# Token order inside each 128-token tile changed from (i, b) to (b, i), across the x loads, scan input staging, pooling, S5 readout and output store

A Trainium2 kernel in Tile, reviewed for correctness before it was run.

## The reference

~~~python
import math
import jax, jax.numpy as jnp
from jax import lax
import numpy as np
D_MODEL = 1024
BATCH = 1
SEQ = 1024
DEPTH = 1
GRID_W = 64
CTX_LEN = 256
D_SSM = D_MODEL // 2
SSM_GROUP_CH = 16
SSM_GROUPS = D_SSM // SSM_GROUP_CH
SSM_STATE = 64
D_POOL = D_MODEL // 2
POOL_WINDOWS = (2, 4, 8, 16)
POOL_GROUP_CH = D_POOL // len(POOL_WINDOWS)
FFN_HIDDEN = ((8 * D_MODEL // 3 + 255) // 256) * 256
RMS_EPS = 1e-6
DT_MIN = 1e-3
DT_MAX = 1e-1
kernel_name = "hybrid_s5_pool_prefix_dit_block"
def rms_norm(x, g):
    x32 = x.astype(jnp.float32)
    y = x32 * lax.rsqrt(jnp.mean(x32 * x32, axis=-1, keepdims=True) + RMS_EPS)
    return (y * g.astype(jnp.float32)).astype(x.dtype)
def modulate(h, shift, scale):
    return h * (1.0 + scale) + shift
def s5_discretize(a_re, a_im, log_dt, b_re, b_im):
    A = lax.complex(a_re.astype(jnp.float32), a_im.astype(jnp.float32))
    dt = jnp.exp(log_dt.astype(jnp.float32))[:, None]
    a_bar = jnp.exp(A * dt)
    B = lax.complex(b_re.astype(jnp.float32), b_im.astype(jnp.float32))
    b_bar = ((a_bar - 1.0) / A)[..., None] * B
    return a_bar, b_bar
def _lin_rec(e1, e2):
    a1, b1 = e1
    a2, b2 = e2
    return a1 * a2, a2 * b1 + b2
def s5_states(u, a_bar, b_bar, s0, reverse):
    bsz, length, _ = u.shape
    ug = u.astype(jnp.float32).reshape(bsz, length, SSM_GROUPS, SSM_GROUP_CH).astype(jnp.complex64)
    bu = jnp.einsum('gpc,blgc->blgp', b_bar, ug)
    if s0 is not None:
        idx = length - 1 if reverse else 0
        bu = bu.at[:, idx].add(a_bar[None] * s0)
    a = jnp.broadcast_to(a_bar, (1, length) + a_bar.shape)
    _, states = lax.associative_scan(_lin_rec, (a, bu), reverse=reverse, axis=1)
    return states
def s5_readout(u_a, st_f, st_b, c_f, c_b, d_skip, w_glu, b_glu):
    bsz, length, _ = u_a.shape
    y = (jnp.einsum('gcp,blgp->blgc', c_f, st_f) + jnp.einsum('gcp,blgp->blgc', c_b, st_b)).real
    y = y.reshape(bsz, length, D_SSM) + d_skip.astype(jnp.float32) * u_a.astype(jnp.float32)
    y = jax.nn.gelu(y)
    return y * jax.nn.sigmoid(y @ w_glu.astype(jnp.float32) + b_glu.astype(jnp.float32))
def pool_mixer(u, pool_w, pool_scale):
    width = u.shape[2]
    pos = jnp.arange(width)
    u32 = u.astype(jnp.float32)
    cs = jnp.pad(jnp.cumsum(u32, axis=2), ((0, 0), (0, 0), (1, 0), (0, 0)))
    outs = []
    for j, w in enumerate(POOL_WINDOWS):
        sl = slice(j * POOL_GROUP_CH, (j + 1) * POOL_GROUP_CH)
        lo = jnp.clip(pos - w // 2, 0, width - 1)
        hi = jnp.clip(pos + w - 1 - w // 2, 0, width - 1) + 1
        csg = cs[..., sl]
        mean = (csg[:, :, hi] - csg[:, :, lo]) / (hi - lo).astype(jnp.float32)[:, None]
        outs.append((mean - u32[..., sl]) @ pool_w[j].astype(jnp.float32))
    return jnp.concatenate(outs, axis=-1) * pool_scale.astype(jnp.float32)
def hybrid_mixer(proj, st_f, st_b, rows, width, c_f, c_b, s5_d, w_glu, b_glu, pool_w, pool_scale,
                 w_branch_a, w_branch_b, w_out):
    bsz, length, _ = proj.shape
    u_a, u_b, gate_a, gate_b = jnp.split(proj, [D_SSM, D_SSM + D_POOL, D_SSM + D_POOL + D_MODEL], axis=-1)
    y_a = s5_readout(u_a, st_f, st_b, c_f, c_b, s5_d, w_glu, b_glu) @ w_branch_a.astype(jnp.float32)
    y_b = pool_mixer(u_b.reshape(bsz, rows, width, D_POOL), pool_w, pool_scale).reshape(bsz, length, D_POOL)
    y_b = y_b @ w_branch_b.astype(jnp.float32)
    merged = jax.nn.sigmoid(gate_a.astype(jnp.float32)) * y_a + jax.nn.sigmoid(gate_b.astype(jnp.float32)) * y_b
    return (merged @ w_out.astype(jnp.float32)).astype(proj.dtype)
def swiglu(h, w_in, w_out):
    gate, up = jnp.split(h @ w_in, 2, axis=-1)
    return (jax.nn.silu(gate) * up) @ w_out
def setup_inputs(seed: int = 0) -> dict:
    key = jax.random.key(seed)
    ks = jax.random.split(key, 28)
    f32 = jnp.float32
    def nrm(k, shape, scale):
        return jax.random.normal(k, shape, f32) * scale
    G, P, CH = SSM_GROUPS, SSM_STATE, SSM_GROUP_CH
    n_idx = jnp.arange(P, dtype=f32)
    return {
        "x": nrm(ks[0], (BATCH, SEQ, D_MODEL), 1.0),
        "c": nrm(ks[1], (BATCH, D_MODEL), 1.0),
        "ctx": nrm(ks[2], (BATCH, CTX_LEN, D_MODEL), 1.0),
        "c_ctx": nrm(ks[3], (D_MODEL,), 1.0),
        "w_mod": nrm(ks[4], (DEPTH, D_MODEL, 6 * D_MODEL), 0.5 * D_MODEL ** -0.5),
        "b_mod": nrm(ks[5], (DEPTH, 6 * D_MODEL), 0.01),
        "norm1_g": 1.0 + nrm(ks[6], (DEPTH, D_MODEL), 0.05),
        "norm2_g": 1.0 + nrm(ks[7], (DEPTH, D_MODEL), 0.05),
        "w_in": nrm(ks[8], (DEPTH, D_MODEL, D_SSM + D_POOL + 2 * D_MODEL), D_MODEL ** -0.5),
        "s5_a_re": -0.5 + nrm(ks[9], (DEPTH, 2, G, P), 0.01),
        "s5_a_im": math.pi * n_idx + nrm(ks[10], (DEPTH, 2, G, P), 0.01),
        "s5_log_dt": jax.random.uniform(ks[11], (DEPTH, 2, G), f32, math.log(DT_MIN), math.log(DT_MAX)),
        "s5_b_re": nrm(ks[12], (DEPTH, 2, G, P, CH), (2 * CH) ** -0.5),
        "s5_b_im": nrm(ks[13], (DEPTH, 2, G, P, CH), (2 * CH) ** -0.5),
        "s5_c_re": nrm(ks[14], (DEPTH, 2, G, CH, P), (2 * P) ** -0.5),
        "s5_c_im": nrm(ks[15], (DEPTH, 2, G, CH, P), (2 * P) ** -0.5),
        "s5_d": nrm(ks[16], (DEPTH, D_SSM), 0.5),
        "w_glu": nrm(ks[17], (DEPTH, D_SSM, D_SSM), D_SSM ** -0.5),
        "b_glu": nrm(ks[18], (DEPTH, D_SSM), 0.01),
        "pool_w": nrm(ks[19], (DEPTH, len(POOL_WINDOWS), POOL_GROUP_CH, POOL_GROUP_CH), POOL_GROUP_CH ** -0.5),
        "pool_scale": 1.0 + nrm(ks[20], (DEPTH, D_POOL), 0.1),
        "w_branch_a": nrm(ks[21], (DEPTH, D_SSM, D_MODEL), D_SSM ** -0.5),
        "w_branch_b": nrm(ks[22], (DEPTH, D_POOL, D_MODEL), D_POOL ** -0.5),
        "w_out": nrm(ks[23], (DEPTH, D_MODEL, D_MODEL), D_MODEL ** -0.5),
        "w_ffn_in": nrm(ks[24], (DEPTH, D_MODEL, 2 * FFN_HIDDEN), D_MODEL ** -0.5),
        "w_ffn_out": nrm(ks[25], (DEPTH, FFN_HIDDEN, D_MODEL), FFN_HIDDEN ** -0.5),
        "final_norm_g": 1.0 + nrm(ks[26], (D_MODEL,), 0.05),
    }
def reference(x, c, ctx, c_ctx, w_mod, b_mod, norm1_g, norm2_g, w_in, s5_a_re, s5_a_im, s5_log_dt,
              s5_b_re, s5_b_im, s5_c_re, s5_c_im, s5_d, w_glu, b_glu, pool_w, pool_scale,
              w_branch_a, w_branch_b, w_out, w_ffn_in, w_ffn_out, final_norm_g):
    bsz, n_tok, _ = x.shape
    rows = n_tok // GRID_W
    ctx_len = ctx.shape[1]
    for i in range(DEPTH):
        last = i == DEPTH - 1
        mod_x = (jax.nn.silu(c) @ w_mod[i] + b_mod[i])[:, None, :]
        mod_c = (jax.nn.silu(c_ctx) @ w_mod[i] + b_mod[i])[None, None, :]
        sh1, sc1, g1, sh2, sc2, g2 = jnp.split(mod_x, 6, axis=-1)
        csh1, csc1, cg1, csh2, csc2, cg2 = jnp.split(mod_c, 6, axis=-1)
        h = modulate(rms_norm(x, norm1_g[i]), sh1, sc1)
        hc = modulate(rms_norm(ctx, norm1_g[i]), csh1, csc1)
        proj = h @ w_in[i]
        proj_c = hc @ (w_in[i][:, :D_SSM] if last else w_in[i])
        a_f, b_f = s5_discretize(s5_a_re[i, 0], s5_a_im[i, 0], s5_log_dt[i, 0], s5_b_re[i, 0], s5_b_im[i, 0])
        a_b, b_b = s5_discretize(s5_a_re[i, 1], s5_a_im[i, 1], s5_log_dt[i, 1], s5_b_re[i, 1], s5_b_im[i, 1])
        c_f = lax.complex(s5_c_re[i, 0].astype(jnp.float32), s5_c_im[i, 0].astype(jnp.float32))
        c_b = lax.complex(s5_c_re[i, 1].astype(jnp.float32), s5_c_im[i, 1].astype(jnp.float32))
        ua_c = proj_c[..., :D_SSM]
        st_cf = s5_states(ua_c, a_f, b_f, None, False)
        st_cb = s5_states(ua_c, a_b, b_b, None, True)
        st_f = s5_states(proj[..., :D_SSM], a_f, b_f, st_cf[:, -1], False)
        st_b = s5_states(proj[..., :D_SSM], a_b, b_b, st_cb[:, 0], True)
        mixed = hybrid_mixer(proj, st_f, st_b, rows, GRID_W, c_f, c_b, s5_d[i], w_glu[i], b_glu[i],
                             pool_w[i], pool_scale[i], w_branch_a[i], w_branch_b[i], w_out[i])
        x = x + g1 * mixed
        h2 = modulate(rms_norm(x, norm2_g[i]), sh2, sc2)
        x = x + g2 * swiglu(h2, w_ffn_in[i], w_ffn_out[i])
        if not last:
            mixed_c = hybrid_mixer(proj_c, st_cf, st_cb, 1, ctx_len, c_f, c_b, s5_d[i], w_glu[i], b_glu[i],
                                   pool_w[i], pool_scale[i], w_branch_a[i], w_branch_b[i], w_out[i])
            ctx = ctx + cg1 * mixed_c
            hc2 = modulate(rms_norm(ctx, norm2_g[i]), csh2, csc2)
            ctx = ctx + cg2 * swiglu(hc2, w_ffn_in[i], w_ffn_out[i])
    return rms_norm(x, final_norm_g)
_drawn_inputs = setup_inputs
def setup_inputs(seed=0):
    import zlib
    import numpy as np
    out = dict(_drawn_inputs(seed))
    spreads = {}
    factors = {'ctx': 64.0,
     'c_ctx': 64.0,
     'b_mod': 5.765,
     'norm1_g': 6.41,
     'norm2_g': 3.575,
     's5_a_re': 64.0,
     's5_a_im': 64.0,
     's5_log_dt': 64.0,
     's5_b_re': 64.0,
     's5_b_im': 64.0,
     's5_c_re': 64.0,
     's5_c_im': 64.0,
     'w_glu': 8.0,
     'b_glu': 64.0,
     'pool_scale': 3.741}
    for name, (base, spread) in spreads.items():
        noise = np.random.default_rng([zlib.crc32(name.encode()), seed]).standard_normal(out[name].shape)
        drawn = base * np.exp(spread * noise) if base else spread * noise
        out[name] = __import__('jax').numpy.asarray(drawn.astype(out[name].dtype))
    for name, factor in factors.items():
        out[name] = (out[name] * factor).astype(out[name].dtype)
    return out
~~~

## The kernel before

This version passed the check below.

Parts that the change does not touch are left out, as marked.

~~~python
import math
from collections import deque
from contextlib import ExitStack
import numpy as np
import concourse.bass as bass
import concourse.tile as tile
from concourse import mybir
from concourse.masks import make_identity
F32 = mybir.dt.float32
F32R = mybir.dt.float32r
I32 = mybir.dt.int32
AF = mybir.ActivationFunctionType
OP = mybir.AluOpType
D = 1024
FFN = 2816
NB = FFN // 256
EPS = 1e-6
WINDOWS = (2, 4, 8, 16)
MAGIC = 12582912.0
def half_pi_parts():
    parts, rest = [], math.pi / 2
    for _ in range(4):
# ... lines 23 to 103 left out
class FfnWeights:
    OPERAND = {"M1": "A11", "M2": "A12", "M5": "S1", "M7": "S3", "M6": "S2", "M3": "S4", "M4": "A22"}
# ... lines 106 to 128 left out
    def prep(self):
# ... lines 130 to 148 left out
        w = K.wt() if self.extra is None or n % 7 < 5 else self.extra.tile([128, 1024], F32R, name="wtx", bufs=2)
# ... lines 150 to 161 left out
class Down:
# ... lines 163 to 167 left out
    def load(self, n):
        K = self.K
# ... lines 170 to 187 left out
class Kernel:
# ... lines 189 to 193 left out
    def pool(self, name, side="left", bufs=1, space=None):
        kw = {"space": space} if space is not None else {"side": side, "reuse_waits": "tile"}
        return self.tc.tile_pool(name=name, bufs=bufs, **kw)
    def tmp(self):
        return self.const.tile([128, 512], F32, name="tmp", bufs=3)
    def raw(self):
        return self.wp.tile([128, 2048], F32, name="raw", bufs=2)
    def wt(self):
        return self.wp.tile([128, 1024], F32R, name="wt", bufs=5)
    def psum(self):
        return self.ps.tile([128, 512], F32, name="ps")
# ... lines 205 to 212 left out
    def rstds(self, pool, cols, tag):
        nc = self.nc
        v, w, y, t = ([pool.tile([128, 1], F32, name=f"{tag}{x}{i}") for i in range(len(cols))] for x in "vwyt")
# ... lines 216 to 227 left out
    def rstd(self, pool, ss, n, tag, bufs=1, V=None):
        V = V or self.nc.vector
        new = lambda x: pool.tile([128, n], F32, name=tag + x, bufs=bufs)
# ... lines 231 to 251 left out
    def run(self):
        tc, nc, es = self.tc, self.nc, self.es
        self.const = es.enter_context(self.pool("const"))
        self.wp = es.enter_context(self.pool("weights"))
        self.ps = es.enter_context(self.pool("ps", bufs=8, space=bass.MemoryType.PSUM))
        self.dram = es.enter_context(self.pool("scratch", space=bass.MemoryType.DRAM))
        es.enter_context(tc.manual_schedule())
        dr = self.dram
        self.uT = [dr.tile([128, 8, 160], F32, name=f"uT{m}") for m in range(4)]
        self.ETd = [[dr.tile([128, 8, 128], F32, name=f"ETd{m}{d}") for d in range(2)] for m in range(4)]
        self.Fd = [dr.tile([128, 2, 8, 128], F32, name=f"Fd{m}") for m in range(4)]
        self.Md = [dr.tile([128, 8, 2, 128], F32, name=f"Md{m}") for m in range(4)]
        self.yT = [dr.tile([128, 8, 128], F32, name=f"yT{m}") for m in range(4)]
        self.dT = [dr.tile([128, 1024], F32, name=f"dT{j}") for j in range(4)]
        self.gd = dr.tile([2, 1024], F32, name="gd")
        self.x1d = [[dr.tile([128, 512], F32, name=f"x1d{t}{q}") for q in range(2)] for t in range(8)]
        self.b0d = [dr.tile([128, 512], F32, name=f"b0d{k}") for k in range(8)]
        self.opd = {(x, i): dr.tile([128, 512], F32, name=f"{x}d{i}") for i in range(NB)
                    for x in ("A11", "A12", "A22", "S1", "S2", "S3", "S4", "T1", "T2", "T3", "T4")}
        self.sigd = {c: [dr.tile([128, 1024], F32, name=f"sig{c}{m}") for m in range(8)] for c in "ab"}
# ... lines 272 to 307 left out
    def weight_order(self):
        W = self.W8 = Weights(self)
# ... lines 310 to 321 left out
    def load_small(self, sp, i):
# ... lines 323 to 326 left out
        self.rows[i] = sp.tile([sum(n for _, n in srcs), 128], F32, name=f"rows{i}")
# ... lines 328 to 331 left out
        if i == 2:
            self.drow = sp.tile([8, 4, 32], F32, name="drow")
            nc.vector.memset(self.drow, 0.0)
            nc.sync.dma_start(self.drow[:, :, 0:16], self.s5_d[0].rearrange("(u g c) -> u g c", g=4, c=16))
    def constants(self):
        nc, const = self.nc, self.const
        self.ident = const.tile([128, 128], F32, name="ident")
        make_identity(nc, self.ident)
        self.ones = const.tile([128, 128], F32, name="ones")
        nc.vector.memset(self.ones, 1.0)
        self.sgn = const.tile([128, 1], F32, name="sgn")
        nc.vector.memset(self.sgn[0:64], -1.0)
        nc.vector.memset(self.sgn[64:128], 1.0)
        self.nsgn = const.tile([128, 1], F32, name="nsgn")
        nc.vector.memset(self.nsgn[0:64], 1.0)
        nc.vector.memset(self.nsgn[64:128], -1.0)
        self.cols = const.tile([128, 88], F32, name="cols")
        self.eyes = self.bpar.tile([128, 16], F32, name="eyes")
# ... lines 350 to 356 left out
    def columns(self, i):
# ... lines 358 to 365 left out
        else:
            nc.vector.tensor_copy(self.cols[:, at:at + n], p[:, :n])
        if i == 1:
            nc.vector.tensor_scalar(self.cols[:, 24:32], self.cols[:, 24:32], 1.0, None, op0=OP.add)
        if i == 2:
            self.dcol = self.bpar.tile([128, 8], F32, name="dcol")
            nc.vector.tensor_copy(self.dcol, p[:, 96:104])
    def window_sizes(self, sp):
        nc, const = self.nc, self.const
        pos = sp.tile([128, 64], F32, name="pos")
        nc.gpsimd.iota(pos, pattern=[[1, 64]], base=0, channel_multiplier=0,
                       allow_small_or_imprecise_dtypes=True)
        self.inv = const.tile([128, 4, 64], F32, name="inv")
        lo = sp.tile([128, 64], F32, name="plo")
        for j, w in enumerate(WINDOWS):
            o = self.inv[:, j]
            nc.vector.tensor_scalar(lo, pos, float(-(w // 2)), 0.0, op0=OP.add, op1=OP.max)
            nc.vector.tensor_scalar(o, pos, float(w // 2), 64.0, op0=OP.add, op1=OP.min)
            nc.vector.tensor_tensor(o, o, lo, op=OP.subtract)
            nc.vector.reciprocal(o, o)
    def modulate(self, p, w, m, z, dst):
        nc = self.nc
        tmp = self.tmp()
        nc.scalar.activation(tmp[:, :w], p[:, :w], AF.Identity, scale=m[:, 2 + z:3 + z], bias=m[:, z:z + 1])
        nc.scalar.activation(dst[0], tmp[:, :w], AF.Copy)
        nc.vector.tensor_tensor(dst[1], tmp[:, :w], dst[0].bitcast(F32), op=OP.subtract)
    def startup(self, hs):
        nc = self.nc
        st = ExitStack()
        sp = st.enter_context(self.pool("startup", side="right"))
        self.hp = hs.enter_context(self.pool("h"))
        self.h = [self.hp.tile([128, 8, 1024], F32R, name=f"h{i}") for i in range(2)]
        x3 = sp.tile([128, 8, 1024], F32, name="x3")
        def load_x(t):
            src = bass.AP(tensor=self.x.tensor, offset=self.x.offset + t * D,
                          ap=[[8 * D, 8], [64 * D, 16], [1, D]])
            nc.sync.dma_start(x3[:, t], src)
        wm = {}
        def load_mod(kp, i):
            wm[kp, i] = sp.tile([128, 4, 2, 256], F32, name="wm", bufs=3)
            for s in range(2):
                c = s * D + kp * 256
                nc.sync.dma_start(wm[kp, i][:, :, s], self.w_mod[0, i * 512:i * 512 + 512, c:c + 256].rearrange(
                    "(k p) m -> p k m", p=128))
        slabs, slab_raw = {}, {}
        def load_slab(k):
            w = sp.tile([128, 384], F32, name="slab", bufs=3)
            nc.sync.dma_start(w, self.w_in[0, k * 128:k * 128 + 128, 512:896])
            slab_raw[k] = w
        def split_slab(k):
            t = self.wt()
            hi, lo = t[:, 0:384], t[:, 384:768]
            nc.scalar.activation(hi, slab_raw[k], AF.Copy)
            nc.vector.tensor_tensor(lo, slab_raw[k], hi.bitcast(F32), op=OP.subtract)
            slabs[k] = (hi, lo)
        ss = sp.tile([128, 8], F32, name="ss")
        def squares(t, engine=None):
            if engine is None:
                nc.scalar.activation(self.h[1][:, 7], x3[:, t], AF.Square, accum_out=ss[:, t:t + 1])
            else:
                engine.scalar_tensor_tensor(self.h[1][:, 6], x3[:, t], 1.0, x3[:, t], op0=OP.mult, op1=OP.mult,
                                            accum_out=ss[:, t:t + 1])
        rs = {}
        def rstds(*ts):
            rs.update(zip(ts, self.rstds(sp, [ss[:, t:t + 1] for t in ts], f"r{ts[0]}")))
        def scale(t, engine):
            if engine is nc.scalar:
                nc.scalar.activation(x3[:, t], x3[:, t], AF.Copy, scale=rs[t])
            else:
                engine.tensor_scalar(x3[:, t], x3[:, t], rs[t], None, op0=OP.mult)
        self.mods = self.bpar.tile([128, 8, 4], F32, name="mods")
        rows = {}
        def mod_rows(kp):
            rows[kp] = sp.tile([128, 512], F32, name="mrow")
# ... lines 440 to 496 left out
        ccols = sp.tile([128, 8, 32], F32, name="ccols")
# ... lines 498 to 620 left out
    def load_ctx(self):
        nc = self.nc
        self.xc = self.raw().rearrange("p (t d) -> p t d", t=2)
        for t in range(8):
            src = bass.AP(tensor=self.ctx.tensor, offset=self.ctx.offset + t * D,
                          ap=[[8 * D, 8], [64 * D, 4], [1, D]])
            nc.sync.dma_start(self.xc[(t % 4) * 32:(t % 4) * 32 + 32, t // 4], src)
    def square_ctx(self, t):
        if t == 0:
            self.css = self.bpar.tile([128, 2, 2], F32, name="css")
# ... lines 631 to 639 left out
    def input_proj(self):
# ... lines 641 to 643 left out
        new_ut = lambda: sp.tile([128, 8, 160], F32, name="ut")
        ut = new_ut()
        hc = [sp.tile([128, 8, 256], F32R, name=f"hc{i}") for i in range(2)]
        pools = [self.pool_diff(sp, j) for j in range(4)]
        def begin(j, ps):
            next(pools[j])
            pools[j].send(ps)
        def chain(*gens):
            for g in gens:
# ... lines 653 to 659 left out
                    begin(j + 1, self.ub[j + 1])
                yield from pools[j]
        pooling = pool_steps()
        for kt, q in ((6, 1), (7, 0), (7, 1)):
            self.mm_ub(kt, q)
            next(mats)
            self.drain(5)
        begin(0, self.ub[0])
        begin(1, self.ub[1])
        def context():
            for kt in range(8):
                p = self.psum()
                for t in range(2):
                    nc.tensor.transpose(p[:, t * 128:t * 128 + 128], self.xc[:, t, kt * 128:kt * 128 + 128], self.ident)
                self.modulate(p, 256, self.mods[:, kt], 1, [b[:, kt] for b in hc])
                yield
            self.W8.load()
        context = context()
        def side():
            i, budget = 0, 0.0
            while True:
                budget += 1.6
                if budget > 0:
                    budget -= next(mats, 0.0)
                if i % 2:
                    next(pooling, None)
                next(context, None)
                i += 1
                yield
        side = side()
        self.ub.append(self.proj(None, side))
        for m in range(4):
            ps = self.proj(hc, side)
            ut = ut if m == 0 else new_ut()
            for q in range(2):
                nc.scalar.activation(ut[:, 4 - 4 * q:8 - 4 * q, 0:128][:, ::-1],
                                     ps[q].rearrange("p (t n) -> p t n", t=4), AF.Copy)
            nc.scalar.activation(ut[:, :, 128:160][:, ::-1], ps[2][:, :256].rearrange("p (t n) -> p t n", t=8), AF.Copy)
            nc.scalar.dma_start(self.uT[m], ut)
        self.gate("b", 0, 1, side)
        for g in (mats, pooling):
            for _ in g:
                pass
        st.close()
    def proj(self, hc=None, side=None, ahead=1):
        wh, wl = self.W8.take(ahead)
        ps = [self.psum() for _ in range(3 if hc else 2)]
        outs = [ps[0], ps[1]] + ([ps[2][:, :256]] if hc else [])
        for k in range(8):
            acts = [tuple(a[:, k, q * 512:q * 512 + 512] for a in self.h) for q in range(2)]
            if hc:
                acts.append((hc[0][:, k], hc[1][:, k]))
            self.mm3(outs, wh[:, k], wl[:, k], acts, k == 0, k == 7)
            if side:
                next(side, None)
        return ps
    def pool_diff(self, ep, j):
        nc = self.nc
        G = nc.vector
        w = WINDOWS[j]
        ps = yield
        up = ep.tile([128, 80, 16], F32, name="up", bufs=2)
        nc.vector.memset(up[:, 0:8], 0.0)
        nc.vector.memset(up[:, 72:80], 0.0)
        for q in range(2):
            nc.scalar.activation(up[:, 8:72].rearrange("p (i t) b -> p t i b", t=8)[:, 4 * q:4 * q + 4],
                                 ps[q].rearrange("p (t i b) -> p t i b", t=4, b=16), AF.Copy)
        yield
        cur, lo, hi, width = up, 0, 80, 2
        while True:
            a, b = (1, 0) if width == 2 else (width // 4, width // 4)
            s = ep.tile([128, 80, 16], F32, name="s", bufs=3)
            n = hi - b - lo - a
            G.tensor_tensor(s[:, lo + a:lo + a + n], cur[:, lo:lo + n], cur[:, lo + a + b:lo + a + b + n], op=OP.add)
            cur, lo, hi = s, lo + a, hi - b
            yield
            if width == w:
                break
            width *= 2
        d = cur[:, 8:72]
        G.tensor_tensor(d, d, self.inv[:, j, :, None].to_broadcast([128, 64, 16]), op=OP.mult)
        yield
        dn = ep.tile([128, 80, 16], F32, name="s", bufs=3)[:, 0:64].rearrange("p (t i) b -> p t i b", t=8)
        G.tensor_tensor(dn.rearrange("p t i b -> p i t b"), d.rearrange("p (i t) b -> p i t b", t=8),
                        up[:, 8:72].rearrange("p (i t) b -> p i t b", t=8), op=OP.subtract)
        nc.sync.dma_start(self.dT[j], dn.rearrange("p t i b -> p (t i b)"))
        yield
    def s5_load_a(self, sp):
        nc = self.nc
        self.nat = sp.tile([64, 3, 2, 64], F32, name="nat")
        for i, a in enumerate((self.s5_a_re, self.s5_a_im)):
            src = bass.AP(tensor=a.tensor, offset=a.offset, ap=[[64, 64], [0, 2], [1, 64]])
            nc.scalar.dma_start(self.nat[:, i], src)
        ldt = sp.tile([64, 1], F32, name="ldt")
        nc.scalar.dma_start(ldt, self.s5_log_dt[0].rearrange("d (g o) -> (d g) o", o=1))
        nc.vector.tensor_copy(self.nat[:, 2].rearrange("q s p -> q (s p)"), ldt.to_broadcast([64, 128]))
    def s5_trans_a(self):
        nc, par = self.nc, self.bpar
        p = self.psum()
        for i in range(3):
            nc.tensor.transpose(p[:, i * 64:i * 64 + 64], self.nat[:, i].rearrange("q s p -> q (s p)"),
                                self.ident[:64, :64])
        self.aparam = par.tile([128, 3, 64], F32, name="aparam")
        nc.vector.tensor_copy(self.aparam.rearrange("p a b -> p (a b)"), p[:, :192])
    def s5_load_b(self):
        nc = self.nc
        self.nats = {}
        raw = self.raw()
        for i, a in enumerate((self.s5_b_re, self.s5_b_im)):
            nc.sync.dma_start(raw[:64, i * 1024:i * 1024 + 1024], a[0].rearrange("d g p c -> (d g) (p c)"))
        v = raw[:64].rearrange("q (m c) -> q m c", c=16)
        self.nats["b"] = [v[:, :, c] for c in range(16)]
    def s5_load_c(self):
        nc = self.nc
        raw = self.raw()
        v = raw[:64].rearrange("q (c i p) -> q c i p", c=16, i=2)
        for i, a in enumerate((self.s5_c_re, self.s5_c_im)):
            nc.sync.dma_start(v[:, :, i], a[0].rearrange("d g c p -> (d g) c p"))
        self.nats["c"] = [raw[:64, c * 128:c * 128 + 128] for c in range(16)]
    def s5_trans_b(self, kind, hf):
        nc = self.nc
        own, exc = (self.own_exc[kind][:, i, :, hf * 8:hf * 8 + 8] for i in range(2))
        p = self.psum()
        for c in range(8):
            nc.tensor.transpose(p[:, c * 64:c * 64 + 64], self.nats[kind][hf * 8 + c], self.ident[:64, :64])
        v = p.rearrange("p (c q) -> p q c", c=8)
        if kind == "c":
# ... lines 787 to 791 left out
    def s5_bbar(self):
        V = Later(self.queue)
# ... lines 794 to 802 left out
    def s5_discretize_a(self):
        N = 64
        par = self.bpar
        V = Later(self.queue)
        self.own_exc = {k: par.tile([128, 2, 64, 16], F32, name=k + "parts") for k in "bc"}
# ... lines 808 to 891 left out
        Pr = par.tile([128, 64, 9], F32, name="Pr")
        Pi = par.tile([128, 64, 9], F32, name="Pi")
# ... lines 894 to 902 left out
        self.beta = par.tile([128, 2, 64], F32, name="beta")
# ... lines 904 to 918 left out
        self.AR, self.AI = (self.par.tile([128, 9, 64], F32, name=n) for n in ("AR", "AI"))
# ... lines 920 to 938 left out
    def build_e(self, sp):
# ... lines 940 to 942 left out
        for i in range(18):
            if i < 16:
                m, d, hf = i // 4, i // 2 % 2, i % 2
                r = slice(d * 32 + m * 8 + hf * 4, d * 32 + m * 8 + hf * 4 + 4)
                pr, pi = (q[:, r, 0:8] for q in (self.Pr, self.Pi))
                if d == 1:
# ... lines 949 to 955 left out
            if len(before) == 2 or i > 15:
# ... lines 957 to 960 left out
                et = sp.tile([128, 512], F32, name="out", bufs=2)
                nc.scalar.activation(et, p, AF.Copy)
                nc.scalar.dma_start(dst.rearrange("p g q -> p (g q)"), et)
            if i < 16:
                before.append((E, self.ETd[m][d][:, hf * 4:hf * 4 + 4]))
            yield 1.9
    def ef_tiles(self, sp):
        return sp.tile([128, 576], F32, name="ef", bufs=4), sp.tile([128, 576], F32, name="eft", bufs=2)
    def build_f(self, sp):
# ... lines 970 to 974 left out
        def end(u, p):
# ... lines 976 to 978 left out
            nc.vector.scalar_tensor_tensor(o, self.eyes, self.dcol[:, u:u + 1], o, op0=OP.mult, op1=OP.add)
            src = bass.AP(tensor=b.tensor, offset=b.offset, ap=[b.ap[0], [16, 8], [1, 128]])
            nc.sync.dma_start(self.Md[u // 2][:, :, u % 2], src)
        for i in range(19):
            u, d = i // 2, 1 - i % 2
            if i < 16:
                if d == 1:
                    kb[u] = sp.tile([128, 240], F32, name="kb", bufs=2)
# ... lines 987 to 999 left out
            if len(before) == 2 or i > 15 and before:
# ... lines 1001 to 1012 left out
                else:
                    nc.scalar.activation(kb[bu][:, 128:240], p[:, 16:128], AF.Copy)
                    k0 = sp.tile([128, 16], F32, name="k0", bufs=2)
# ... lines 1016 to 1020 left out
    def chunk_states(self, es):
        nc, vp = self.nc, self.vp
        self.V = V = [vp.tile([128, 9, 32, 20], F32, name=f"V{d}") for d in range(2)]
        ep = es.enter_context(self.pool("epool", side="right"))
        U, ET = {}, {}
        def load_u(m):
            U[m] = ep.tile([128, 8, 160], F32, name="U", bufs=4)
            nc.sync.dma_start(U[m], self.uT[m].rearrange("(g c) t n -> (c t) g n", g=8))
        def load_e(m, d):
            ET[m, d] = ep.tile([128, 8, 128], F32, name="ET", bufs=4)
# ... lines 1031 to 1034 left out
        self.work = self.sp.tile([128, 5, 640], F32, name="work")
# ... lines 1036 to 1057 left out
    def scan_steps(self):
        nc, sp, V = self.nc, self.sp, self.V
        C, A = nc.vector, nc.scalar
# ... lines 1061 to 1090 left out
        X = work[:, 0:4].rearrange("p (z i) (s q) -> p z (i s) q", z=2, q=64)
# ... lines 1092 to 1108 left out
        T = [V[0][:, 0, :, 0:16], V[1][:, 8, :, 0:16]]
# ... lines 1110 to 1118 left out
        for s in range(1, 8):
            for d in range(2):
                axpy(d, V[d][:, s, :, 0:16], T[d], Ts[d], s if d == 0 else 8 - s, 16)
                yield from spend(2.8)
    def gate(self, name, m0, m1, side=None, ahead=1):
        for m in range(m0, m1):
            self.sigmoids(name, m, self.proj(None, side, ahead))
    def sigmoids(self, name, m, ps, qs=(0, 1)):
        for q, p in zip(qs, ps):
            sg = self.tmp()
            self.nc.scalar.activation(sg, p, AF.Sigmoid)
            self.nc.scalar.dma_start(self.sigd[name][m][:, q * 512:q * 512 + 512], sg)
    def f_loads(self, fp, m):
        nc = self.nc
        Fw = fp.tile([128, 2, 8, 128], F32, name="Fw", bufs=2)
        nc.sync.dma_start(Fw, self.Fd[m])
        M = fp.tile([128, 4, 2, 128], F32, name="M", bufs=2)
        nc.sync.dma_start(M, self.Md[m].rearrange("(g c) t u n -> c t g u n", g=4)[0:16].rearrange(
            "c t g u n -> (c t) g (u n)").rearrange("p g (u n) -> p g u n", u=2))
        U = fp.tile([128, 8, 128], F32, name="U2", bufs=2)
        nc.sync.dma_start(U, self.uT[m].rearrange("(g c) t n -> (c t) g n", g=8)[:, :, 0:128])
        return Fw, M, U
    def f_phase(self, fp, m, loads):
        nc = self.nc
        Fw, M, U = loads[m]
        y = fp.tile([128, 8, 128], F32, name="y")
        for hf in range(2):
            p = self.psum()
            for i in range(4):
                g = hf * 4 + i
                o = p[:, i * 128:i * 128 + 128]
                nc.tensor.matmul(o, M[:, i, hf], U[:, g], start=True, stop=False, skip_group_check=True)
                for d in range(2):
                    nc.tensor.matmul(o, Fw[:, d, g], self.V[d][:, d:d + 8, m * 8 + g, 0:16],
                                     start=False, stop=(d == 1), skip_group_check=True)
            nc.scalar.activation(y[:, hf * 4:hf * 4 + 4], p.rearrange("p (j n) -> p j n", j=4), AF.Gelu_apprx_tanh)
        if m < 2:
            loads.append(self.f_loads(fp, m + 2))
        for t in range(8):
            nc.sync.dma_start(self.yT[m][:, t].rearrange("(g c) n -> c g n", c=16), y[t * 16:t * 16 + 16])
    def at1(self, dt=F32R):
        return self.ap1.tile([128, 512], dt, name="a1", bufs=36)
    def at2(self, dt=F32R):
        return self.ap2.tile([128, 512], dt, name="a2", bufs=32)
    def ld(self, src=None):
        t = self.bp.tile([128, 512], F32, name="ld", bufs=8)
        if src is not None:
            self.nc.sync.dma_start(t, src)
        return t
    def split_a(self, src, new):
        hi, lo = new(), new()
        self.nc.scalar.activation(hi, src, AF.Copy)
        self.nc.vector.tensor_tensor(lo, src, hi.bitcast(F32), op=OP.subtract)
        return hi, lo
    def mod_sections(self, todo):
        nc = self.nc
        w, acc, gathered = {}, {}, []
        n, ahead = 16 * len(todo), 3
        def load(i):
            if i < n:
                h, k = divmod(i, 8)
                c = todo[h // 2] * D + h % 2 * 512
                w[i] = self.ld()
                nc.sync.dma_start(w[i], self.w_mod[0, k * 128:k * 128 + 128, c:c + 512])
        def gather():
            hs = [h for h, (_, done) in acc.items() if done][:4]
            p = self.psum()
            for i, h in enumerate(hs):
                for j in range(4):
                    nc.tensor.matmul(p[32 * j:32 * j + 32, i * 128:i * 128 + 128], self.ones[:, 0:32],
                                     acc[h][0][:, j * 128:j * 128 + 128], start=True, stop=True, skip_group_check=True)
# ... lines 1190 to 1194 left out
        def finish():
# ... lines 1196 to 1199 left out
            for i, h in enumerate(hs):
                s, q = todo[h // 2], h % 2
                if q == 0:
                    self.section[s] = self.const.tile([128, 8], F32, name=f"cols{s}")
# ... lines 1204 to 1230 left out
    def row(self, src, name):
        row = self.rp.tile([128, 1024], F32, name=name)
        self.nc.sync.dma_start(row, bass.AP(tensor=src.tensor, offset=src.offset, ap=[[0, 128], [1, D]]))
        return row
    def late_gates(self):
# ... lines 1236 to 1238 left out
        def tiles():
            srcs = []
            for kind, j in todo:
                for q in range(2):
                    srcs.append((kind, j, q, self.dT[j][:, q * 512:q * 512 + 512] if kind == "d" else
                                 self.yT[j][:, q * 4:q * 4 + 4].rearrange("p t n -> p (t n)")))
            got = [self.ld(srcs[i][3]) for i in range(3)]
# ... lines 1246 to 1251 left out
        def pool_mm(j):
            ps = [self.psum() for _ in range(2)]
            self.mm3(ps, ph[:, j], pl[:, j], ds.pop(j), True, True)
            row = []
            for q in range(2):
                t = self.tmp()
                nc.scalar.activation(t, ps[q], AF.Copy, scale=self.cols[:, 80 + j:81 + j])
                row.append(self.split_a(t, self.at1))
            self.yb.append(row)
# ... lines 1261 to 1277 left out
    def branch(self, acts, left, side=None):
        wh, wl = self.W8.take(min(2, left))
        ps = [self.psum() for _ in range(2)]
        for k in range(4):
            self.mm3(ps, wh[:, k], wl[:, k], acts[k], k == 0, k == 3)
            if side and k % 2:
                next(side, None)
        return ps
    def branches(self):
        nc = self.nc
        ya = []
        for m in range(4):
            ps = self.branch(self.ys, 2, self.sections)
            ts = []
            for q in range(2):
                t, u = self.ld(), self.ld()
                nc.scalar.activation(t, ps[q], AF.Sigmoid, bias=self.cols[:, 84 + m:85 + m])
                hi, lo = self.ys[m][q]
                nc.vector.tensor_tensor(u, hi.bitcast(F32), lo.bitcast(F32), op=OP.add)
# ... lines 1297 to 1310 left out
            pa = self.branch(ya, 14 - 2 * m, self.sections)
            if m in (3, 6):
                self.finish_sections()
            if m == 3:
                self.g1row = self.row(self.gd[0], "g1row")
            if m + 1 < 8:
                g = load_gates(m + 1)
            for q in range(2):
                nc.vector.tensor_tensor(ga[q], pa[q], ga[q], op=OP.mult)
            for q in range(2):
                nc.vector.tensor_tensor(ga[q], ga[q], gb[q], op=OP.add)
            merged.append([self.split_a(ga[q], self.at2 if m < 4 else self.at1) for q in range(2)])
            if m >= 5:
                self.out_weights(m - 5, 0)
        return merged
    def out_weights(self, k, q):
        w = self.ld(self.w_out[0, k * 128:k * 128 + 128, q * 512:q * 512 + 512])
        self.nc.vector.tensor_tensor(w, w, self.g1row[:, q * 512:q * 512 + 512], op=OP.mult)
        self.W[k, q] = self.split_a(w, self.at1 if q == 0 else self.at2)
    def out_proj(self, merged, rows):
        nc, W = self.nc, self.W
        self.up = FfnWeights(self)
        self.up.load(0)
        self.up.load(1)
        def mm(p, k, t, q):
            s = slice((t % 4) * 128, (t % 4) * 128 + 128)
            mh, ml = (a[:, s] for a in merged[k][t // 4])
            wh, wl = W[k, q]
            nc.tensor.matmul(p, mh, wh, start=(k == 0), stop=False)
            nc.tensor.matmul(p, mh, wl, start=False, stop=False)
            nc.tensor.matmul(p, ml, wh, start=False, stop=(k == 7))
        x1 = [[None, None] for _ in range(8)]
        xl = {}
        def load_x(t, q):
            src = bass.AP(tensor=self.x.tensor, offset=self.x.offset + t * D + q * 512,
                          ap=[[8 * D, 8], [64 * D, 16], [1, 512]])
            xl[t, q] = self.ld(src)
        def evac(p, t, q):
            x1[t][q] = self.at1(F32)
            nc.vector.tensor_tensor(x1[t][q], p, xl.pop((t, q)), op=OP.add)
        ps = [self.psum() for _ in range(8)]
        for k in range(8):
            if k + 3 < 8:
                self.out_weights(k + 3, 0)
            self.out_weights(k, 1)
            if k >= 6:
                load_x(2 * k - 12, 0)
                load_x(2 * k - 11, 0)
            for t in range(8):
                mm(ps[t], k, t, 0)
                if k == 7:
                    if t + 4 < 8:
                        load_x(t + 4, 0)
                    evac(ps[t], t, 0)
        h2 = [[None, None] for _ in range(8)]
        sh2, sc2 = self.section[3], self.section[4]
        rs, xs = {}, {}
        def norm(t):
            rs[t] = self.row_rstd(x1[t], "n")
        def scale(t):
            xs[t] = [self.at1(F32) for _ in range(2)]
            nc.vector.tensor_scalar(xs[t][0], x1[t][0], rs[t], None, op0=OP.mult)
            nc.scalar.activation(xs[t][1], x1[t][1], AF.Copy, scale=rs[t])
        def transposed(hh, kt, tm, eng):
            p = self.psum()
            for i in range(4):
                nc.tensor.transpose(p[:, i * 128:i * 128 + 128],
                                    xs[hh * 4 + i][kt // 4][:, (kt % 4) * 128:(kt % 4) * 128 + 128], self.ident)
            if eng is nc.vector:
                eng.tensor_scalar(tm, p, sc2[:, kt:kt + 1], sh2[:, kt:kt + 1], op0=OP.mult, op1=OP.add)
            else:
# ... lines 1382 to 1389 left out
        def trans1():
# ... lines 1391 to 1398 left out
            V = nc.vector
# ... lines 1400 to 1421 left out
        T = {n: [] for n in ("T1", "T2", "T3", "T4")}
# ... lines 1423 to 1453 left out
    def row_rstd(self, xt, tag):
        nc, bp = self.nc, self.bp
        ss = bp.tile([128, 2], F32, name=tag + "ss", bufs=2)
        for q in range(2):
            nc.scalar.activation(self.tmp(), xt[q], AF.Square, accum_out=ss[:, q:q + 1])
        s1 = bp.tile([128, 1], F32, name=tag + "s1", bufs=2)
        nc.vector.tensor_tensor(s1, ss[:, 0:1], ss[:, 1:2], op=OP.add)
        return self.rstd(bp, s1, 1, tag, 6)
    def ffn_in(self, h2, T, trans1):
        nc, up = self.nc, self.up
        B = {"B11": [h2[k][0] for k in range(4)], "B21": [h2[k][0] for k in range(4, 8)],
             "B12": [h2[k][1] for k in range(4)], "B22": [h2[k][1] for k in range(4, 8)], **T}
        V, A = nc.vector, nc.scalar
# ... lines 1467 to 1653 left out
    def ffn_out(self):
        nc = self.nc
        V, A = nc.vector, nc.scalar
        rows = self.raw()
        for i, v in enumerate((self.gd[1], self.final_norm_g)):
            nc.sync.dma_start(rows[:, i * D:i * D + D], bass.AP(tensor=v.tensor, offset=v.offset, ap=[[0, 128], [1, D]]))
        g2, fin = ([rows[:, i * D + q * 512:i * D + q * 512 + 512] for q in range(2)] for i in range(2))
        R = range(4)
# ... lines 1662 to 1667 left out
        def tiles(p, w, i, a, first, on):
# ... lines 1669 to 1672 left out
            nc.tensor.matmul(p, al[:, s], wh, start=False, stop=i == NB - 1, skip_group_check=on)
        def product(ps, first=True, late=0, done=None, n=2):
            for i in range(NB - late):
                w = self.down.take()
                for a in R:
                    tiles(ps[a], w, i, a, first, not first)
                run(n)
            ws = [self.down.take() for _ in range(late)]
            for a in R if late else ():
                for j, w in enumerate(ws):
                    tiles(ps[a], w, NB - late + j, a, first, not first)
                run()
                done(a)
# ... lines 1686 to 1688 left out
        ss = self.bp.tile([128, 2, 4], F32, name="fss")
        x1 = {}
        def load_x1(h, q):
            for a in R:
                t = x1[h * 4 + a, q] = self.at1(F32)
                nc.sync.dma_start(t, self.x1d[h * 4 + a][q])
        def copies(ps):
            ts = [self.at2(F32) for _ in R]
            for t, p in zip(ts, ps):
                todo(A.activation, t, p, AF.Copy)
            return ts
# ... lines 1700 to 1714 left out
        Y = banks()
# ... lines 1716 to 1718 left out
        X = banks()
# ... lines 1720 to 1733 left out
        F = banks()
# ... lines 1735 to 1738 left out
            todo(V.tensor_tensor, q5[a], F[a], q[a], op=OP.add)
        Z = banks()
        product(Z)
        st = [self.bp.tile([128, 2], F32, name=f"fst{a}") for a in R]
        for a in R:
            x = x1[4 + a, 1]
            todo(V.tensor_tensor, q5[a], Z[a], q5[a], op=OP.add)
            todo(scaled_add, q5[a], q5[a], 1, x)
            todo(square, x, st[a][:, 1:2])
            todo(V.tensor_tensor, x, x, fin[1], op=OP.mult)
        product(F, False)
        s4 = self.bp.tile([128, 4], F32, name="fs4")
        for a in R:
            todo(scaled_add, F[a], None, 1, x1[a, 1])
            todo(square, x1[a, 1], ss[:, 1, a:a + 1])
        r4 = []
        todo(V.tensor_tensor, s4, ss[:, 0], ss[:, 1], op=OP.add)
        todo(lambda: r4.append(self.rstd(self.bp, s4, 4, "g")))
        for a in R:
            todo(lambda a=a: outputs(a, r4[0][:, a:a + 1], 0))
        s2 = [self.bp.tile([128, 2], F32, name=f"fs2{i}") for i in range(2)]
        def done(a):
            x = x1[4 + a, 0]
            scaled_add(Z[a], None, 0, x)
            square(x, st[a][:, 0:1])
            V.tensor_tensor(s2[a // 2][:, a % 2:a % 2 + 1], st[a][:, 0:1], st[a][:, 1:2], op=OP.add)
            def pair():
                r = self.rstd(self.bp, s2[a // 2], 2, "f", 2)
                for b in range(2):
                    outputs(4 + a - 1 + b, r[:, b:b + 1], 1)
            if a % 2:
                todo(pair)
        product(Z, False, 6, done, 3)
    def out_rows(self, t, q):
        return bass.AP(tensor=self.out.tensor, offset=self.out.offset + t * D + q * 512,
                       ap=[[8 * D, 8], [64 * D, 16], [1, 512]])
_INS = ["x", "c", "ctx", "c_ctx", "w_mod", "b_mod", "norm1_g", "norm2_g", "w_in", "s5_a_re", "s5_a_im",
        "s5_log_dt", "s5_b_re", "s5_b_im", "s5_c_re", "s5_c_im", "s5_d", "w_glu", "b_glu", "pool_w",
        "pool_scale", "w_branch_a", "w_branch_b", "w_out", "w_ffn_in", "w_ffn_out", "final_norm_g"]
_OUTS = [((1, 1024, 1024), "float32")]
def kernel(**inputs):
    import numpy as _np
    import concourse.bacc as _bacc
    import concourse.tile as _tile
    from concourse import mybir as _mybir
    from concourse.bass_utils import run_bass_kernel_spmd as _run
    nc = _bacc.Bacc("TRN2", target_bir_lowering=False, num_devices=1)
    arrays, args = {}, {}
    for name in _INS:
        a = _np.ascontiguousarray(inputs[name])
        arrays[f"in_{name}_dram"] = a
        args[name] = nc.dram_tensor(f"in_{name}_dram", a.shape, _mybir.dt.from_np(a.dtype), kind="ExternalInput").ap()
    (shape, dtype), = _OUTS
    out = nc.dram_tensor("out_0_dram", shape, _mybir.dt.from_np(_np.dtype(dtype)), kind="ExternalOutput").ap()
    with _tile.TileContext(nc, schedule_with_timeline_sim=True) as tc:
        with ExitStack() as es:
            Kernel(tc, es, args, out).run()
    r = _run(nc, [arrays], core_ids=[0])
    return r.results[0]["out_0_dram"]
~~~

## The change

Each tile t holds the 128 tokens b*64 + i*8 + t. The change lets the partition index be b*8 + i instead of i*16 + b, so the x loads and output stores walk DRAM with a single row step of 8*D and lead with a dimension of 16 instead of 8. The scan and the pooling still want i outer and b inner, so the permutation moves into the PSUM evacuations on ScalarE and into the last vector subtract of the pooling. No instruction is added, and the results should equal the previous ones.

~~~diff
--- before.py
+++ after.py
@@ -397,9 +397,9 @@
         self.h = [self.hp.tile([128, 8, 1024], F32R, name=f"h{i}") for i in range(2)]
         x3 = sp.tile([128, 8, 1024], F32, name="x3")
         def load_x(t):
             src = bass.AP(tensor=self.x.tensor, offset=self.x.offset + t * D,
-                          ap=[[8 * D, 8], [64 * D, 16], [1, D]])
+                          ap=[[64 * D, 16], [8 * D, 8], [1, D]])
             nc.sync.dma_start(x3[:, t], src)
         wm = {}
         def load_mod(kp, i):
             wm[kp, i] = sp.tile([128, 4, 2, 256], F32, name="wm", bufs=3)
@@ -691,10 +691,10 @@
         for m in range(4):
             ps = self.proj(hc, side)
             ut = ut if m == 0 else new_ut()
             for q in range(2):
-                nc.scalar.activation(ut[:, 4 - 4 * q:8 - 4 * q, 0:128][:, ::-1],
-                                     ps[q].rearrange("p (t n) -> p t n", t=4), AF.Copy)
+                nc.scalar.activation(ut[:, 4 - 4 * q:8 - 4 * q, 0:128].rearrange("p t (i b) -> p t i b", b=16)[:, ::-1],
+                                     ps[q].rearrange("p (t b i) -> p t i b", t=4, b=16), AF.Copy)
             nc.scalar.activation(ut[:, :, 128:160][:, ::-1], ps[2][:, :256].rearrange("p (t n) -> p t n", t=8), AF.Copy)
             nc.scalar.dma_start(self.uT[m], ut)
         self.gate("b", 0, 1, side)
         for g in (mats, pooling):
@@ -722,9 +722,9 @@
         nc.vector.memset(up[:, 0:8], 0.0)
         nc.vector.memset(up[:, 72:80], 0.0)
         for q in range(2):
             nc.scalar.activation(up[:, 8:72].rearrange("p (i t) b -> p t i b", t=8)[:, 4 * q:4 * q + 4],
-                                 ps[q].rearrange("p (t i b) -> p t i b", t=4, b=16), AF.Copy)
+                                 ps[q].rearrange("p (t b i) -> p t i b", t=4, b=16), AF.Copy)
         yield
         cur, lo, hi, width = up, 0, 80, 2
         while True:
             a, b = (1, 0) if width == 2 else (width // 4, width // 4)
@@ -738,12 +738,12 @@
             width *= 2
         d = cur[:, 8:72]
         G.tensor_tensor(d, d, self.inv[:, j, :, None].to_broadcast([128, 64, 16]), op=OP.mult)
         yield
-        dn = ep.tile([128, 80, 16], F32, name="s", bufs=3)[:, 0:64].rearrange("p (t i) b -> p t i b", t=8)
-        G.tensor_tensor(dn.rearrange("p t i b -> p i t b"), d.rearrange("p (i t) b -> p i t b", t=8),
+        dn = ep.tile([128, 80, 16], F32, name="s", bufs=3)[:, 0:64].rearrange("p r s -> p (r s)")
+        G.tensor_tensor(dn.rearrange("p (t b i) -> p i t b", t=8, b=16), d.rearrange("p (i t) b -> p i t b", t=8),
                         up[:, 8:72].rearrange("p (i t) b -> p i t b", t=8), op=OP.subtract)
-        nc.sync.dma_start(self.dT[j], dn.rearrange("p t i b -> p (t i b)"))
+        nc.sync.dma_start(self.dT[j], dn)
         yield
     def s5_load_a(self, sp):
         nc = self.nc
         self.nat = sp.tile([64, 3, 2, 64], F32, name="nat")
@@ -1150,9 +1150,10 @@
                 nc.tensor.matmul(o, M[:, i, hf], U[:, g], start=True, stop=False, skip_group_check=True)
                 for d in range(2):
                     nc.tensor.matmul(o, Fw[:, d, g], self.V[d][:, d:d + 8, m * 8 + g, 0:16],
                                      start=False, stop=(d == 1), skip_group_check=True)
-            nc.scalar.activation(y[:, hf * 4:hf * 4 + 4], p.rearrange("p (j n) -> p j n", j=4), AF.Gelu_apprx_tanh)
+            nc.scalar.activation(y[:, hf * 4:hf * 4 + 4].rearrange("p j (b i) -> p j i b", b=16),
+                                 p.rearrange("p (j i b) -> p j i b", j=4, b=16), AF.Gelu_apprx_tanh)
         if m < 2:
             loads.append(self.f_loads(fp, m + 2))
         for t in range(8):
             nc.sync.dma_start(self.yT[m][:, t].rearrange("(g c) n -> c g n", c=16), y[t * 16:t * 16 + 16])
@@ -1342,9 +1343,9 @@
         x1 = [[None, None] for _ in range(8)]
         xl = {}
         def load_x(t, q):
             src = bass.AP(tensor=self.x.tensor, offset=self.x.offset + t * D + q * 512,
-                          ap=[[8 * D, 8], [64 * D, 16], [1, 512]])
+                          ap=[[64 * D, 16], [8 * D, 8], [1, 512]])
             xl[t, q] = self.ld(src)
         def evac(p, t, q):
             x1[t][q] = self.at1(F32)
             nc.vector.tensor_tensor(x1[t][q], p, xl.pop((t, q)), op=OP.add)
@@ -1770,9 +1771,9 @@
                 todo(pair)
         product(Z, False, 6, done, 3)
     def out_rows(self, t, q):
         return bass.AP(tensor=self.out.tensor, offset=self.out.offset + t * D + q * 512,
-                       ap=[[8 * D, 8], [64 * D, 16], [1, 512]])
+                       ap=[[64 * D, 16], [8 * D, 8], [1, 512]])
 _INS = ["x", "c", "ctx", "c_ctx", "w_mod", "b_mod", "norm1_g", "norm2_g", "w_in", "s5_a_re", "s5_a_im",
         "s5_log_dt", "s5_b_re", "s5_b_im", "s5_c_re", "s5_c_im", "s5_d", "w_glu", "b_glu", "pool_w",
         "pool_scale", "w_branch_a", "w_branch_b", "w_out", "w_ffn_in", "w_ffn_out", "final_norm_g"]
 _OUTS = [((1, 1024, 1024), "float32")]
~~~

## The check

The check is the build for the chip, then a run in the instruction-level simulator with its race detector on. The run must end, and the outputs must be finite and agree with the reference within bounds. The ways it can end:

A. it passes
B. a data race: two accesses to the same memory (SBUF, PSUM or DRAM) that nothing orders, a PSUM bank conflict among them
C. a semaphore race: a wait that different increments can meet, or an increment or clear that is not ordered with a wait and can change what the wait sees
D. deadlock or hang: instructions wait on each other for ever, whether the build finds the cycle, the simulator stops, or the run times out
E. NaN or inf turns up in an output or on the way
F. wrong values: finite, but they differ from the reference by more than the check allows
G. a read of memory that was never written or still holds another tile's data, or an access out of bounds
H. the build refuses the kernel: no space, an operand or instruction that the hardware rules do not allow, or a check of the builder such as low-precision accumulation
I. the chip stops the program with an error

## The review, before the run

The main risk is a producer or consumer left in the old order. A smaller one is an operand whose view has too many dimensions or does not cover its tile.

**x load.** `[[64 * D, 16], [8 * D, 8], [1, D]]` puts token b*64 + i*8 + t on partition b*8 + i. The last row is 15*64 + 7*8 + 7 = 1023, so it stays in bounds. 64D is 8 times 8D, so the two outer dims form one run of 128 rows at step 8D. The Trainium skill's page "DMA: Bandwidth & Descriptors" derives the engine count from the slowest dims of both sides, so leading with 16 instead of 8 is legal and useful. The transposes carry this order into the columns of `h` as (t, b, i). The norm statistics are per partition and do not depend on order.

**Scan input.** `ps[q]` is now (t b i), with t=4, b=16, i=8. It is read as `p t i b` with steps 128, 1, 8. The output view of `ut[..., 0:128]` splits 128 into i step 16 and b step 1, and dim 1 is still reversed over t. `uT` therefore keeps n = i*16 + b. That matches `V[d][:, d:d + 8, m * 8 + g, 0:16]` (i outer, b inner) and both unchanged `uT` loads. The context columns 128:160 come from `load_ctx`, which keeps its own order of 8 by 4, and their evacuation line is untouched.

**Pooling.** `up` is indexed by (i t) position and then b. The new read `p (t b i) -> p t i b` delivers element (t, i, b) to position i*8+t, row b. The window sums and `inv` are unchanged. The final subtract writes `dn` at t*128 + b*8 + i, with shape [128, 8, 8, 16] on all three operands. The map is a bijection onto 0..1023, so the DMA to `dT` reads no unwritten bytes. `[:, 0:64]` of an [80, 16] row is contiguous, so `p r s -> p (r s)` is a valid merge. The tile keeps its tag, shape and `bufs=3`.

**Readout.** The PSUM tile `p` has columns (j i b), because both `U` and `V` do. The Gelu writes `y` at j*128 + b*8 + i. Two halves of 4 by 128 cover `y` fully. The `yT` DMAs copy n unchanged, so `yT` is (t, b, i), like `dT` and like the gate sigmoids in `sigd`, which come straight from `h`.

**Merge to output.** In `out_proj`, tile t takes columns (t%4)*128 of `merged[k][t//4]`, so its output partitions are b*8 + i. The residual `load_x(t, q)` and `out_rows` both use the new pattern. `x1d`, the second norm and the FFN carry tokens as opaque positions. The FFN halves still split by t, so each half holds the same tokens as before.

**Operand rules.** Every new view has at most three free dims. ScalarE already used three in the pooling evacuation, and VectorE used three in the old `dn` view. A negative t step was already present. All data is 4 bytes wide, so strided PSUM reads are aligned and only slower.

**Ordering.** The instruction sequence, engines, tiles, slots and PSUM groups are the same under `manual_schedule`. Tile derives the same dependencies, because each changed access touches the same tile or bank region as before. No semaphore or slot count moves, so no new race or deadlock arises. The output stores of different t remain disjoint rows, and different q remain disjoint columns.

**Numerics.** Each token goes through the same arithmetic in the same accumulation order, in a different column or partition. No new overflow or rounding appears.

The least trusted place is the omitted middle of the kernel (`late_gates`, the rest of the FFN, `outputs`), where a hard-wired (i b) view could hide. The visible interfaces are `dT`, `yT`, `sigd`, `x1d` and `out_rows`. All of them carry whole 512-column blocks or whole 128-row tiles, so nothing there needs i or b separately.

Chances: A 93%, B 1%, C 0.5%, D 0.5%, E 0.5%, F 2.5%, G 0.5%, H 1.3%, I 0.2%.

Forecast: A

## The result

The version passed the check. It also gave the right result on a Trainium2 chip.

## Which parts matter

Each of these was run through the same check:

- the change without its part at lines 401 to 401 (from `ap=[[8 * D, 8], [64 * D, 16], [1, D]])`) of the kernel before: gave wrong values ("output 0 (1, 1024, 1024): relative error 1.375e+00 (under 2e-2 is asked for); farthest at (0, 492, 412): 5.963545322418213 for -9.499863624572754")
- the change without its part at lines 695 to 696 (from `nc.scalar.activation(ut[:, 4 - 4 * q:8 - 4 * q, 0:128][:, ::-1],`) of the kernel before: gave wrong values ("output 0 (1, 1024, 1024): relative error 1.021e-01 (under 2e-2 is asked for); farthest at (0, 192, 621): -1.4379427433013916 for -0.29431161284446716")
- the change without its part at lines 742 to 745 (from `dn = ep.tile([128, 80, 16], F32, name="s", bufs=3)[:, 0:64].rearrange(`) of the kernel before: gave wrong values ("output 0 (1, 1024, 1024): relative error 1.371e+00 (under 2e-2 is asked for); farthest at (0, 1014, 277): 9.06309986114502 for -7.212953090667725")

## Why

Each tile t holds the 128 tokens b*64 + i*8 + t, with 16 values of b and 8 of i. The change replaces partition i*16 + b by b*8 + i. Only partitions 0 and 127 keep their token, because 15i = 7b has only the solutions (0, 0) and (7, 15). A producer and a consumer that disagree therefore misplace 126 of 128 tokens per tile, in bounds and without NaN.

**Entry.** `ap=[[64 * D, 16], [8 * D, 8], [1, D]]` in `load_x` of `startup` sets the new order, and the columns of `h` inherit it as (t, b, i). The run without this line gave a relative error of 1.375. The new reads of `ps[q]` for `ut` and `up` still expected (t, b, i), while `h` held the old order.

**Scan.** The scan needs i outer and b inner: `chunk_states` loads `uT` as it did before, and the readout takes `self.V[d][:, d:d + 8, m * 8 + g, 0:16]`. The staging line reads `ps[q].rearrange("p (t b i) -> p t i b", t=4, b=16)` with steps 128, 1 and 8, and writes n = i*16 + b. The reversal over t is kept by `[:, ::-1]`. With the old evacuation the scan received tokens in the wrong order, and the run gave 0.1021, which is smaller but still above 2e-2. Its farthest point is token 192 (b=3, i=0, t=0), which moves from partition 3 to 24.

**Pooling.** `up` keeps its layout by position i*8 + t and then b, so the window sums and `inv` need no change. Its read became `p (t b i) -> p t i b`. The final subtract writes through `dn.rearrange("p (t b i) -> p i t b", t=8, b=16)`, a one-to-one map onto 0..1023. The unchanged one-dimensional rows of `dT` are thus fully written in the (t, b, i) order of `yT` and `sigd`, which the merge in `branches` needs. The run without the new `dn` and subtract lines left `dT` in the old order and gave 1.371.

**Readout and exit.** The Gelu reads `p (j i b) -> p j i b` and writes through `p j (b i) -> p j i b`, so `yT` agrees with `dT` and with `sigd`, which comes directly from `h`. The residual `load_x(t, q)` in `out_proj` and `out_rows` use the same pattern as the first load. The norms work per token, and the FFN halves split by t, so neither depends on the order inside a tile. Leaving the old pattern in `out_rows` alone would permute the rows of the result; leaving it in the residual load would add the wrong x. Both are read from the code, not run.

**Ordering and operand rules.** No instruction, tile, slot or PSUM group was added or moved. Each changed access covers the same tile or bank region, so Tile derives the same dependencies. The views have at most three free dimensions, which the earlier code already used on both engines. All elements are 4 bytes wide, so the strided starts stay aligned to the element size, as the Trainium skill's page "SBUF — State Buffer" requires.

**Not settled.** The `up` read, the Gelu views, the residual load and `out_rows` were each not run without their change. The passing run shows that they agree with the rest; what each slip alone would cost is deduced from the layout. Speed is not shown either.

## On a chip

The chip run agreed with the simulator pass: the version also gave the right result on a Trainium2 chip. Speed stays open. By the Trainium skill's page "DMA: Bandwidth & Descriptors", the engine count follows from the slowest dimensions of both sides, so a leading 16 instead of 8 may use more engines, but no timing is shown.

## The review in hindsight

The forecast was right. The deciding steps were the index traces: "`uT` therefore keeps n = i*16 + b" and "The final subtract writes `dn` at t*128 + b*8 + i". Each names a place where a run with the part left out gave wrong values, and the x load that fixes the order was traced first.

One step is weaker than it reads. "All of them carry whole 512-column blocks or whole 128-row tiles, so nothing there needs i or b separately" infers the order-independence of the later stages from the shape of the interfaces. A full block can still be viewed as (i b) inside a stage. The review named this as its least trusted place and left a small chance for F, and the passing run closed it.

"legal and useful" for the leading 16 goes half a step too far: legality was argued, while usefulness needs a timing that is not shown.

## What to carry to other kernels

When a change permutes the order inside a tile, list every place where the order enters, is regrouped or leaves, and write the flat index at each one. In this kernel three such places, each reverted alone, gave finite wrong values with errors from 0.10 to 1.38, and none of these three runs was reported as a race or a build refusal. Check that stages which need the old order get it through an explicit view, and that branches merged later arrive in one common order.
